# A change to a kernel

A Trainium2 kernel in raw Bass. Each change is traced through the code before it is run; then its result is given, and at the end why.

## The inputs

From the reference program:

~~~python
D_MODEL = 1024
BATCH = 1
SEQ = 1024
DEPTH = 1
DEC_BATCH = 8
DEC_SEQ = 8
PAST_LEN = 4096
PAGE_SIZE = 128
HEAD_DIM = 64
A_HEADS = 6
A_WIDTH = A_HEADS * HEAD_DIM
A_DECAY_LORA = 64
A_ICLR_LORA = 64
A_GATE_LORA = 128
A_GN_EPS = 64e-5
A_COLS = 3 * A_WIDTH + A_DECAY_LORA + A_ICLR_LORA + A_GATE_LORA
SB_HEADS = 4
SB_WIDTH = SB_HEADS * HEAD_DIM
SB_COLS = 3 * SB_WIDTH
SB_BIAS_INIT = -8.0
DIL_GROUPS = ((128, 1), (512, 4), (2048, 16))
DIL_HEADS_PER_GROUP = 2
DIL_HEADS = DIL_HEADS_PER_GROUP * len(DIL_GROUPS)
DIL_WIDTH = DIL_HEADS * HEAD_DIM
DIL_OUT_WIDTH = DIL_HEADS_PER_GROUP * HEAD_DIM
DIL_COLS = 3 * DIL_WIDTH
ALIBI_MAX_EXP = 8.0
N_BRANCHES = 3
GATE_COLS = N_BRANCHES * D_MODEL
IN_COLS = A_COLS + SB_COLS + DIL_COLS + GATE_COLS
D_FF = ((8 * D_MODEL // 3 + 127) // 128) * 128
CONV_WIDTH = 3
Q_BLOCK = 128
NORM_EPS = 1e-6
kernel_name = "hybrid_rwkv7_stickbreak_dilated_decoder_step"
~~~

The reference program's inputs, by name, type and shape:

~~~text
x_prompt: float32 [1, 1024, 1024]
x_sample: float32 [8, 8, 1024]
cache_sb_k: float32 [1, 320, 128, 4, 64]
cache_sb_v: float32 [1, 320, 128, 4, 64]
page_table: int32 [8, 32]
cache_win0: float32 [1, 8, 128, 2, 2, 64]
cache_win1: float32 [1, 8, 512, 2, 2, 64]
cache_win2: float32 [1, 8, 2048, 2, 2, 64]
state_wkv: float32 [1, 8, 6, 64, 64]
state_shift: float32 [1, 8, 1024]
state_conv: float32 [1, 8, 2, 5632]
norm_mix: float32 [1, 1024]
w_in: float32 [1, 1024, 6400]
rwkv_mu: float32 [1, 1408]
rwkv_w0: float32 [1, 384]
rwkv_w2: float32 [1, 64, 384]
rwkv_a0: float32 [1, 384]
rwkv_a2: float32 [1, 64, 384]
rwkv_g2: float32 [1, 128, 384]
rwkv_k_k: float32 [1, 384]
rwkv_k_a: float32 [1, 384]
rwkv_r_k: float32 [1, 6, 64]
rwkv_ln_w: float32 [1, 384]
rwkv_ln_b: float32 [1, 384]
sb_bias: float32 [1, 4]
w_branch_a: float32 [1, 384, 1024]
w_branch_b: float32 [1, 256, 1024]
w_branch_c: float32 [1, 128, 1024]
w_out: float32 [1, 1024, 1024]
norm_ffn: float32 [1, 1024]
w_up: float32 [1, 1024, 5632]
conv_w: float32 [1, 3, 5632]
conv_b: float32 [1, 5632]
w_down: float32 [1, 2816, 1024]
norm_final: float32 [1024]
~~~

## The kernel

This version passes the check below. Parts that the changes do not touch are left out, as marked.

~~~python
from contextlib import ExitStack, contextmanager
import numpy as np
import concourse.bass as bass
from concourse import mybir
ALU = mybir.AluOpType
ACT = mybir.ActivationFunctionType
AX = mybir.AxisListType
F32, F32R, I32 = mybir.dt.float32, mybir.dt.float32r, mybir.dt.int32
P = 128
D = 1024
KT = D // P
SEQ, NB, NQ = 1024, 8, 8
TS = NB * NQ
T = SEQ + TS
TP = T + NB
HD = 64
AH, AW = 6, 384
AT = 11
GATE_TILE, IN_TILES = 26, 50
PAIRS = 3
# ... lines 21 to 29 left out
CHUNK = 64
NU = SEQ // CHUNK + 1
LEVELS = 6
CH = ((0, 384), (384, 352), (736, 352))
# ... lines 34 to 97 left out
def high(eng, dst, src):
    return eng.tensor_copy(dst.bitcast(F32R), src)
def low(eng, dst, x, xh):
    return eng.tensor_tensor(dst.bitcast(F32R), x, xh, ALU.subtract)
def product(nc, out, w, x, start, stop):
    (wh, wl), (xh, xl) = ((t.bitcast(F32R) for t in pair) for pair in (w, x))
    nc.tensor.matmul(out, wh, xl, start=start, stop=False)
    nc.tensor.matmul(out, wh, xh, start=False, stop=False)
    return nc.tensor.matmul(out, wl, xh, start=False, stop=stop)
# ... lines 107 to 109 left out
def semaphores(g, made=()):
    made = list(made)
    def sem(name):
        made.append(g.nc.alloc_semaphore(name))
        return made[-1]
    g.sem = sem
    yield
    g.nc.clear_and_free_semaphores(made)
    g.nc.all_engine_barrier()
def build(nc, a, outs, scratch):
    with ExitStack() as ctx:
        g = Tensors()
        g.nc, g.a, g.o, g.dr = nc, a, outs, scratch
        sb = lambda name, shape, dt=F32: ctx.enter_context(nc.sbuf_tensor(name, shape, dt))
        g.ps = ctx.enter_context(nc.psum_tensor("ps", [P, 8, 512], F32))
# ... lines 125 to 130 left out
        g.inv = sb("inv", [P, TP])
        c0 = PROWS["conv_b"][0]
        g.cb = g.par[:, c0:c0 + UT]
        g.col = lambda name, i: g.par[:, PROWS[name][0] + i:PROWS[name][0] + i + 1]
        tensor = lambda name, shape: nc.sbuf_tensor(name, shape, F32)
# ... lines 136 to 174 stand in the diff
    NJ = NT + 1
    RX, RG = len(g.s_xs), 2
    tokens = lambda j: P if j < NT else TS
    with ExitStack() as ctx:
        sb = lambda name, shape, dt=F32: ctx.enter_context(nc.sbuf_tensor(f"ld_{name}", shape, dt))
        prow = sb("prow", [NPROW, P])
        cwrow = sb("cwrow", [UT, 3, P])
        crow = g.avt[0:2 * NB, :, :].rearrange("p k t -> p (k t)")[:, 0:2 * FF]
# ... lines 183 to 188 left out
        room = g.pa[:, :, :].rearrange("p k t -> p (k t)")
        xrow = room[:, 0:NJ * D].rearrange("p (i d) -> p i d", d=D)
        shrow = room[0:NB, NJ * D:(NJ + 1) * D]
        last = g.branches[0:NB + 1, 5, 0:D]
        xt = g.branches[:, 0:5, :].rearrange("p a t -> p (a t)")[:, 0:RX * D].rearrange("p (i k n) -> p i k n", i=RX, n=P)
        names = ("row", "par", "xt", "xc", "xg", "h", "l", "pt", "pc", "z", "ss", "mean", "root", "inv", "bt", "bc", "nl", "lt",
# ... lines 195 to 198 left out
        with nc.Block() as block:
            @block.sync
            def _(eng):
                def load(dst, src, sem, count):
                    eng.dma_start(dst, src).then_inc(s[sem], 16)
# ... lines 204 to 216 left out
                for j in range(NJ):
                    n = tokens(j)
                    eng.wait_ge(s["xc"], 2 * (j + 1))
                    eng.dma_start(g.dr["xt"][:, :, j * P:j * P + n], xt[:, j % RX, :, 0:n]).then_inc(g.s_xs[j % RX], 16)
                eng.wait_ge(s["lc"], 2)
                eng.dma_start(g.o["shift_prompt"][0], last[0:1, :]).then_inc(g.s_ls, 16)
                eng.dma_start(g.o["shift_sample"][0], last[1:1 + NB, :]).then_inc(g.s_ls, 16)
            @block.tensor
            def _(eng):
                eng.wait_ge(s["row"], 16 * rows[0])
                nc.tensor.transpose(g.ps[:, 4, 0:NPROW], prow[:, :], g.ident[0:NPROW, 0:NPROW]).then_inc(s["pt"], 1)
                for j in range(NJ):
                    n = tokens(j)
                    eng.wait_ge(s_x[j], 16)
                    for h in range(2):
# ... lines 232 to 239 left out
                        mm.then_inc(s["xt"], 1)
# ... lines 241 to 267 left out
            def _(eng):
# ... lines 269 to 272 left out
                for j in range(NJ):
# ... lines 274 to 276 left out
                    for h in range(2):
                        u = 2 * j + h
                        eng.wait_ge(s["xt"], u + 1)
                        if j >= RX:
                            eng.wait_ge(g.s_xs[j % RX], 16)
# ... lines 282 to 284 left out
                    nc.scalar.copy(g.xh[:, :, j * P:j * P + n].bitcast(F32R), xg[:, j % RG, :, 0:n]).then_inc(s["h"], 1)
# ... lines 286 to 291 left out
            def _(eng):
                eng.memset(ss[:, :], 1.0).then_inc(s["z"], 1)
                eng.memset(g.inv[:, T:TP], 1.0).then_inc(s["z"], 1)
                for j in range(NJ):
                    n = tokens(j)
                    eng.wait_ge(s["h"], j + 1)
                    low(eng, g.xl[:, :, j * P:j * P + n], xg[:, j % RG, :, 0:n], g.xh[:, :, j * P:j * P + n]).then_inc(s["l"], 1)
                eng.wait_ge(s["ph"], 1)
                low(eng, g.xl[:, :, T:TP], prev[:, :, :], g.xh[:, :, T:TP]).then_inc(s["l"], 1)
            @block.vector
            def _(eng):
# ... lines 303 to 306 left out
                for j in range(NJ):
# ... lines 308 to 312 left out
                    for h in range(2):
                        u = 2 * j + h
                        eng.wait_ge(s["xt"], u + 1)
# ... lines 316 to 328 left out
                high(eng, g.xh[:, :, T:TP], prev[:, :, :]).then_inc(s["ph"], 1)
# ... lines 330 to 344 left out
def a_project(g):
    nc, a, pa, V_ = g.nc, g.a, g.pa, g.nc.vector
    w = a["w_in"][0].rearrange("(k p) f -> p k f", p=P)
    R, K, V, LWA = 0, 3, 6, 9
    NJ = SEQ // P + 1
# ... lines 350 to 353 left out
    with ExitStack() as ctx:
        sb = lambda name, shape, dt=F32: ctx.enter_context(nc.sbuf_tensor(name, shape, dt))
        wt = sb("ap_wt", [P, KT, P])
        wl, wh = sb("ap_wl", [P, 2, KT, P]), sb("ap_wh", [P, 2, KT, P])
# ... lines 358 to 377 left out
        with nc.Block() as block:
            @block.sync
            def _(eng):
                for t in range(IN_TILES):
                    if t:
                        eng.wait_ge(s["ws"], t)
                    eng.dma_start(wt[:, :, :], w[:, :, t * P:(t + 1) * P]).then_inc(s["w"], 16)
# ... lines 385 to 391 left out
            def _(eng):
                for t in range(IN_TILES):
                    eng.wait_ge(s["wh"], t + 1)
                    low(eng, wl[:, t % 2], wt[:, :, :], wh[:, t % 2]).then_inc(s["ws"], 1)
            @block.tensor
            def _(eng):
# ... lines 398 to 402 left out
                def bonus(p, c, b):
                    c0, n = TILES[c]
                    nc.tensor.matmul(g.ps[:, 6 + b, 0:n], g.blk, g.at[:, p, c0:c0 + n], start=True, stop=True).then_inc(s["bs"], 1)
# ... lines 406 to 454 left out
                for t in range(IN_TILES):
                    b = t % 2
                    eng.wait_ge(s["ws"], t + 1)
# ... lines 458 to 466 left out
            def _(eng):
                def sigmoid(p, half, c, b):
                    c0, n = TILES[c]
                    dst, par = ((ld, "rwkv_w0"), (g.av[:, p, :], "rwkv_a0"))[half]
                    eng.wait_ge(s["lo"], 6 * p + 3 * half + c + 1)
                    nc.scalar.activation(dst[:, c0:c0 + n], g.ps[:, 6 + b, 0:n], ACT.Sigmoid, bias=g.col(par, p)).then_inc(s["lx"], 1)
                def prepare(p, k):
# ... lines 474 to 481 left out
                    elif k == 2:
# ... lines 483 to 487 left out
                        nc.scalar.activation(e0, pa[:, K + p, :], ACT.Square, scale=g.col("rwkv_k_k", p)).then_inc(s["kk"], 1)
# ... lines 489 to 504 left out
                    elif k == 7:
                        eng.wait_ge(s["took"], 6 * p + 3)
                        eng.dma_start(g.bonus[p], bn).then_inc(s["bn"], 16)
                        eng.wait_ge(s["r0"], p + 1)
                        nc.scalar.activation(e0, ld, ACT.Exp, scale=RATE).then_inc(s["ex"], 1)
                for t in range(AT, IN_TILES):
# ... lines 511 to 514 left out
                    eng.dma_start(g.pj[t - AT], row(t)).then_inc(s_st[t % 2], 16)
                    if t == AT:
                        eng.wait_ge(s["mix"], AT)
                        nc.scalar.activation(pa[0:HD, LWA, :], pa[0:HD, LWA, :], ACT.Tanh).then_inc(s["th"], 1)
# ... lines 519 to 524 left out
            def _(eng):
# ... lines 526 to 532 left out
                for i, sem in enumerate(g.s_xs):
                    eng.wait_ge(sem, 16 * len(range(i, SEQ // P + 1, len(g.s_xs))))
                eng.wait_ge(g.s_ls, 32)
                def weights(t):
                    if t < IN_TILES:
                        eng.wait_ge(s["w"], 16 * (t + 1))
                        if t >= 2:
                            eng.wait_ge(s["mm"], t - 1)
                        high(eng, wh[:, t % 2], wt[:, :, :]).then_inc(s["wh"], 1)
# ... lines 542 to 551 left out
                def bonus(p, c, b):
                    c0, n = TILES[c]
                    eng.wait_ge(s["bs"], 3 * p + c + 1)
                    V_.tensor_tensor(bn[:, c0:c0 + n], g.ps[:, 6 + b, 0:n], pa[:, V + p, c0:c0 + n], ALU.mult).then_inc(s["took"], 1)
# ... lines 556 to 559 left out
                def prepare(p, k):
# ... lines 561 to 580 left out
                    elif k == 4:
# ... lines 582 to 584 left out
                        V_.scalar_tensor_tensor(out=g.at[:, p, :], in0=pa[:, R + p, :], scalar=g.col("rwkv_r_k", p),
                                                in1=pa[:, K + p, :], op0=ALU.mult, op1=ALU.mult).then_inc(s["rk"], 1)
# ... lines 587 to 593 left out
                    elif k == 6:
# ... lines 595 to 597 left out
                        V_.tensor_tensor(pa[:, R + p, :], pa[:, R + p, :], e0, ALU.mult).then_inc(s["r0"], 1)
# ... lines 599 to 611 left out
                for t in range(IN_TILES):
                    weights(t + 1)
                    eng.wait_ge(s["mm"], t + 1)
                    if t >= 2:
                        eng.wait_ge(s["mix"], min(t - 1, AT))
# ... lines 617 to 624 left out
                    if t == AT:
                        k0 = PROWS["rwkv_k_a"][0]
                        V_.tensor_scalar(omk[:, :], g.par[:, k0:k0 + PAIRS], -1.0, 1.0, ALU.mult, ALU.add).then_inc(s["om"], 1)
                        link(V_.memset(nrm[TS:P, :, NJ - 1, :], 1.0))
                    prepare(*step(t))
                    if t == LAST:
                        link(V_.tensor_tensor(end[:, :, :], end[:, :, :], mid[:, :, :], ALU.subtract))
                        V_.tensor_tensor(end[:, 0:NU - 2, :], end[:, 0:NU - 2, :], mid[:, 1:NU - 1, :], ALU.add).then_inc(s["end"], 1)
# ... lines 633 to 649 left out
def delta(g, ctx):
    nc, a, pa, V_ = g.nc, g.a, g.pa, g.nc.vector
    sb = lambda name, shape, dt=F32: ctx.enter_context(nc.sbuf_tensor(f"dp_{name}", shape, dt))
# ... lines 653 to 688 left out
    with nc.Block() as block:
# ... lines 690 to 708 left out
            eng.tensor_tensor(both[:, :], g.ident[:, 0:C], g.ident[:, C:P], ALU.add).then_inc(s["id"], 1)
# ... lines 710 to 734 left out
        def _(eng):
# ... lines 736 to 887 left out
            def part(bk, lhs, rhs, sem):
# ... lines 889 to 1074 left out
def a_finish(g):
    nc, a, oa, V_ = g.nc, g.a, g.oa, g.nc.vector
    NJ = SEQ // P + 1
# ... lines 1078 to 1080 left out
        sb = lambda name, shape, dt=F32: ctx.enter_context(nc.sbuf_tensor(name, shape, dt))
# ... lines 1082 to 1196 left out
def stage_branch_b(g):
    nc = g.nc
    with ExitStack() as ctx:
        g.pk = ctx.enter_context(nc.sbuf_tensor("bs_pk", [P, 2, NB // 2, 4, 256], F32))
        g.pv0 = ctx.enter_context(nc.sbuf_tensor("bs_pv0", [P, 1, NB // 2, 4, 256], F32))
        g.pt = ctx.enter_context(nc.sbuf_tensor("bs_pt", [1, NB * NPAGE], I32))
        g.hide = ctx.enter_context(nc.sbuf_tensor("bs_hide", [P, 2, TS], I32))
        g.hot = ctx.enter_context(nc.sbuf_tensor("bs_hot", [P, SBH], F32))
        g.s_pt, g.s_bc, g.s_pv0 = g.sem("bs_pt"), g.sem("bs_c"), g.sem("bs_pv0")
        g.s_pk = [[g.sem(f"bs_pk{n}{i}") for i in range(NB // 2)] for n in range(2)]
        b_prompt(g)
        b_sample(g)
def b_prompt(g):
    nc, a, V_ = g.nc, g.a, g.nc.vector
    NT = SEQ // P
    with ExitStack() as ctx:
        sb = lambda name, shape, dt=F32: ctx.enter_context(nc.sbuf_tensor(f"bq_{name}", shape, dt))
# ... lines 1214 to 1217 left out
        at = sb("at", [P, NA, 2, 512])
        tri = sb("tri", [P, 2, P])
# ... lines 1220 to 1233 left out
        with nc.Block() as block:
# ... lines 1235 to 1322 left out
            def _(eng):
                high(eng, tri[:, 0, :], g.tri).then_inc(s["t"], 1)
                high(eng, tri[:, 1, :], g.untri).then_inc(s["t"], 1)
                for i in range(NUN):
# ... lines 1327 to 1330 left out
                    high(eng, sph[:, i % NS, :, c0:512], sp[:, i % NL, :, c0:512]).then_inc(s["sh"], 1)
                    eng.wait_ge(s["sh"], i + 1)
                    low(eng, spl[:, i % NS, :, c0:512], sp[:, i % NL, :, c0:512], sph[:, i % NS, :, c0:512]).then_inc(s["sl"], 1)
            @block.scalar
            def _(eng):
                nc.scalar.preload_act_table_set("natural_log_exp_and_others")
                for j in range(0, NT + 1, 2):
                    n = P if j < NT else TS
                    eng.wait_ge(s["kt"], j + 1)
                    nc.scalar.copy(g.kvt[0:n, j, :], g.ps[0:n, O0, :]).then_inc(s["ka"], 1)
# ... lines 1341 to 1358 left out
            def _(eng):
                V_.memset(zero[:, :], 0.0).then_inc(s["c"], 1)
                for j in range(1, NT + 1, 2):
                    eng.wait_ge(s["kt"], j + 1)
                    V_.tensor_copy(g.kvt[:, j, :], g.ps[:, O0 + 1, :]).then_inc(s["kv"], 1)
# ... lines 1364 to 1367 left out
                for i in range(NUN + 4):
# ... lines 1369 to 1391 left out
                    if 2 <= i < NUN + 2:
                        k = i - 2
                        c0 = skip(k)
                        eng.wait_ge(s["tri"], k + 1)
# ... lines 1396 to 1406 left out
def b_sample(g):
# ... lines 1408 to 1413 left out
    with ExitStack() as ctx:
        sb = lambda name, shape, dt=F32: ctx.enter_context(nc.sbuf_tensor(f"bs_{name}", shape, dt))
# ... lines 1416 to 1455 left out
        with nc.Block() as block:
# ... lines 1457 to 1586 left out
            def _(eng):
                eng.wait_ge(s["init"], 2)
                for p in range(2):
                    for e in range(2):
                        rows, h = slice(HD * e, HD * e + HD), 2 * p + e
                        V_.tensor_copy(qz[rows, p, :, NQ * h:NQ * h + NQ],
                                       g.qb[rows, p, SEQ:T].rearrange("r (b q) -> r b q", q=NQ)).then_inc(s["q"], 1)
# ... lines 1594 to 1683 left out
def stage_branch_c(g):
    nc = g.nc
    with ExitStack() as ctx:
        g.new = g.over_c[0:TS, 0:6 * P].rearrange("t (a g n) -> t a g n", a=2, g=3)
        g.s_w = [g.sem(f"cs_w{b}") for b in range(NB)]
        g.win0 = ctx.enter_context(nc.sbuf_tensor("cs_win0", [P, NB // 2, 13, 2 * P], F32))
        g.win1 = ctx.enter_context(nc.sbuf_tensor("cs_win1", [P, NB // 2, 13, 2 * P], F32))
        c_prompt(g)
        c_sample(g)
# ... lines 1693 to 1698 left out
def c_prompt(g):
    nc, a, V_, qc = g.nc, g.a, g.nc.vector, g.qc
    NT = SEQ // P
    with ExitStack() as ctx:
        sb = lambda name, shape, dt=F32: ctx.enter_context(nc.sbuf_tensor(name, shape, dt))
        jbias = sb("cq_jbias", [P, 2, 2, 384])
        bias = g.over_c[:, 6 * P:6 * P + 512].rearrange("p (e n) -> p e n", n=256)
        sc = sb("cq_sc", [P, 2, 2, 384])
# ... lines 1707 to 1731 left out
        def queries(i, x):
            kind, m = units[i]
            return (0, m) if kind == F else (1 + x // 2, ("eighth", m))
        def keys(i, x):
            kind, m = units[i]
# ... lines 1737 to 1742 left out
        with nc.Block() as block:
            @block.sync
            def _(eng):
# ... lines 1746 to 1750 left out
                def store(dst, src):
                    eng.dma_start(dst, src).then_inc(s["st"], 16)
# ... lines 1753 to 1783 left out
            def _(eng):
                def scores(i):
                    if i >= 2:
                        eng.wait_ge(s["sc"], i - 1)
                    kind, m = units[i]
                    for x in parts(i):
                        gi, kb = keys(i, x)
                        if m == 0:
                            eng.wait_ge(g.s_qc[gi], 16)
                            eng.wait_ge(g.s_qc[3 + gi], 16)
# ... lines 1794 to 1799 left out
                def fill(f):
# ... lines 1801 to 1805 left out
                    for q, (gi, m) in enumerate(tiles):
                        eng.wait_ge(g.s_qc[(3 + 3 * n if what == "new" else 6 if what == "v" else 3) + gi], 16)
# ... lines 1808 to 1833 left out
                def final(h):
                    eng.wait_ge(s["fin"], h + 1)
                    eng.wait_ge(s["sc"], NUN - 1)
# ... lines 1837 to 1852 left out
            def _(eng):
                def filled(f):
# ... lines 1855 to 1859 left out
                    else:
                        dst = vt if what == "v" else kt
# ... lines 1862 to 1869 left out
                def weights(h):
                    eng.wait_ge(s["df"], h + 1)
                    nc.scalar.activation(st[:, h, 1:3], st[:, h, 1:3], ACT.Exp).then_inc(s["e2"], 1)
# ... lines 1873 to 1875 left out
                for i in range(NUN + 2):
# ... lines 1877 to 1880 left out
                    if i < NUN:
                        kind, m = units[i]
                        eng.wait_ge(s["nm"], i + 1)
                        for e in range(2):
                            nc.scalar.activation(sc[:, i % 2, e, skip(i):width(i)], sc[:, i % 2, e, skip(i):width(i)], ACT.Exp,
                                                 bias=res[:, kind, m, P + 2 + e:P + 3 + e],
                                                 accum_out=res[:, kind, m, P + e:P + e + 1]).then_inc(s["ex"], 1)
# ... lines 1888 to 1894 left out
            def _(eng):
# ... lines 1896 to 1921 left out
                for i in range(NUN + 2):
                    if i < NUN:
                        kind, m = units[i]
# ... lines 1925 to 1928 left out
                        if m == 0:
                            eng.wait_ge(s["c" if kind == J else "cb"], 16)
                        shift = bias[:, :, c0:c1] if kind == F else jbias[:, m // 4]
                        V_.scalar_tensor_tensor(out=sc[:, k, :, c0:c1], in0=g.ps[:, 2 * k:2 * k + 2, c0:c1], scalar=HD ** -0.5,
                                                in1=shift, op0=ALU.mult, op1=ALU.add).then_inc(s["sc"], 1)
                        eng.wait_ge(s["sc"], i + 1)
                        V_.tensor_reduce(mx[:, :], sc[:, k, :, c0:c1], AX.X, ALU.max).then_inc(s["mx"], 1)
                        eng.wait_ge(s["mx"], i + 1)
                        V_.tensor_scalar(res[:, kind, m, neg], mx[:, :], -1.0, None, ALU.mult).then_inc(s["nm"], 1)
                        eng.wait_ge(s["nm"], i + 1)
                    if i >= 2:
                        kind, m = units[i - 2]
                        eng.wait_ge(s["o"], i - 1)
                        V_.tensor_copy(res[:, kind, m, values], g.ps[:, 6 + i % 2, 0:P]).then_inc(s["oe"], 1)
# ... lines 1943 to 1954 left out
def c_sample(g):
    nc, a, V_, qc = g.nc, g.a, g.nc.vector, g.qc
    STEP = (1, 4, 8)
    CLS = [(gi, r) for gi in range(3) for r in range(STEP[gi])]
    OF = (slice(0, 1), slice(1, 5), slice(5, 13))
    NC = len(CLS)
    S0 = 192
    with ExitStack() as ctx:
        sb = lambda name, shape, dt=F32: ctx.enter_context(nc.sbuf_tensor(f"cs_{name}", shape, dt))
# ... lines 1964 to 1966 left out
        over = g.over_c[:, 6 * P:]
        qf = over[:, 0:384].rearrange("p (g b e q) -> p g b e q", g=3, b=NB, e=2)
        kT = sb("kT", [P, 4, 4, P])
        hot = over[:, 384:592].rearrange("p (c n) -> p c n", n=16)
        bias = over[:, 592:592 + 3 * S0].rearrange("p (g n) -> p g n", n=S0)
        flat = kT[:, :, :, :].rearrange("p x c n -> p (x c n)")
        sc = flat[:, 0:3 * S0].rearrange("p (g n) -> p g n", n=S0)
        st = sb("st", [P, 4])
        pn = flat[0:TS, 3 * S0:3 * S0 + 3 * P].rearrange("p (g n) -> p g n", n=P)
        o = flat[:, 1024:1024 + P]
# ... lines 1977 to 1979 left out
        names = ("c", "h", "z", "q", "tp", "ta", "tv", "s", "sn", "sc", "mx", "nm", "ex", "iv", "t", "pm", "pn", "o", "ot", "of")
        s = {n: g.sem(f"cs_{n}") for n in names}
        with nc.Block() as block:
            @block.sync
            def _(eng):
# ... lines 1985 to 1990 stand in the diff
                eng.memset(qf[:, :, :, :, :], 0.0).then_inc(s["z"], 1)
            @block.tensor
            def _(eng):
                def turn(gr, x):
# ... lines 1995 to 2042 left out
            def _(eng):
# ... lines 2044 to 2053 left out
                nc.scalar.activation(sc[:, :, :], sc[:, :, :], ACT.Exp, bias=st[:, 1:2]).then_inc(s["ex"], 1)
            @block.vector
            def _(eng):
# ... lines 2057 to 2081 left out
                V_.scalar_tensor_tensor(out=sc[:, :, :], in0=g.ps[:, 0:3, 0:S0], scalar=HD ** -0.5, in1=bias[:, :, :],
                                        op0=ALU.mult, op1=ALU.add).then_inc(s["sc"], 1)
                eng.wait_ge(s["sc"], 1)
                V_.tensor_reduce(st[:, 0:1], sc[:, :, :], AX.XY, ALU.max).then_inc(s["mx"], 1)
# ... lines 2086 to 2097 left out
                V_.tensor_reduce(st[:, 2:3], sc[:, :, :], AX.XY, ALU.add).then_inc(s["iv"], 1)
# ... lines 2099 to 2103 left out
                eng.wait_ge(s["of"], 1)
                for e in range(2):
                    rows = slice(HD * e, HD * e + HD)
                    V_.tensor_copy(g.oc[rows, SEQ:T].rearrange("p (b q) -> p b q", q=NQ),
                                   g.ps[rows, 6, 0:P].rearrange("p (b e q) -> p b e q", e=2, q=NQ)[:, :, e, :])
# ... lines 2109 to 2127 stand in the diff
        with nc.Block() as block:
            @block.sync
            def _(eng):
                for n, (f, i) in enumerate(units):
                    if n >= NG:
                        eng.wait_ge(s["m"], n - NG + 1)
# ... lines 2134 to 2182 stand in the diff
                    eng.wait_ge(s["b"], n + 1)
                    eng.wait_ge(s_g[n % NG], 16 * (n // NG + 1))
                    if i == 0 and f >= 2:
                        eng.wait_ge(s["ml"], f - 1)
# ... lines 2187 to 2201 stand in the diff
    w_up = a["w_up"][0].rearrange("(k p) f -> p k f", p=P)
    w_down = a["w_down"][0].rearrange("(k p) f -> p k f", p=P)
    S0, E = 2 + SEQ, EXT - 2
    samp = lambda t, o: t[:, S0:EXT].rearrange("p (b q) -> p b q", q=NQ + 2)[:, :, o:o + NQ]
    column = lambda t, half, j: t[:, half * FT + j:half * FT + j + 1]
    columns = ((lambda t, k: t[:, k, 0:SEQ], lambda r: r[:, 0:SEQ]),
               (lambda t, k: t[:, k, SEQ:T].rearrange("p (b q) -> p b q", q=NQ), lambda r: samp(r, 0)))
    free = g.branches[:, :, :].rearrange("p a t -> p (a t)")
# ... lines 2210 to 2222 left out
    NJ = SEQ // P + 1
# ... lines 2224 to 2226 left out
    cols = (slice(0, 768), slice(768, T))
    blocks = (range(0, 6), range(6, NJ))
    chunks = lambda n: GROUPS[units[n][3]] if units[n][:2] == ("down", L) else CH
    with ExitStack() as ctx:
        sb = lambda name, shape, dt=F32: ctx.enter_context(nc.sbuf_tensor(f"fu_{name}", shape, dt))
        ah, al = sb("ah", [P, PART, T]), sb("al", [P, PART, T])
        wt, wl, wh, READY = g.wt, g.wl, g.wh, 2
# ... lines 2234 to 2237 left out
        acc = {"sq": u[:, 1, 2:2 + T], "fq": inv}
        whole = slice(0, T)
        gain, last = cv[:, 0, 0:D], cv[0:TS, 1, 0:D]
        rows = lambda j: x1[:, :, j * P:(j + 1) * P] if j < NJ - 1 else last.rearrange("p (k n) -> p k n", n=P)
        names = ("z", "mm", "ev", "wh", "ws", "sync", "pool", "vec", "sq", "ac", "xh", "xl", "sm", "mean", "root", "inv",
# ... lines 2243 to 2248 stand in the diff
                  "down": lambda i, t, h: w_down[:, parts[i][0]:parts[i][0] + parts[i][1], t * P:(t + 1) * P]}
        def ups(eng, body):
            for j in range(FT):
                body(next(i for i, (j0, nj) in enumerate(parts) if j0 <= j < j0 + nj), j)
        with nc.Block() as block:
            @block.sync
            def _(eng):
                for n, (kind, i, t, h) in enumerate(units):
                    if n < READY:
                        continue
                    if n > READY:
                        eng.wait_ge(s["ws"], n - READY)
                    eng.dma_start(wt[:, 0:width(n)], source[kind](i, t, h)).then_inc(s["w"], 16)
                for j in range(NJ):
                    eng.wait_ge(s["ya"] if j % 2 == 0 else s["yv"], j // 2 + 1)
                    dst = g.o["y_prompt"][0, j * P:(j + 1) * P, :] if j < NJ - 1 else g.o["y_sample"].rearrange("b q d -> (b q) d")
                    eng.dma_start(dst.rearrange("t (k n) -> t k n", n=P), rows(j)).then_inc(s["out"], 16)
# ... lines 2266 to 2269 left out
            def _(eng):
                def weights(n):
                    if n < NUM:
                        eng.wait_ge(s["wh"], n - READY + 1)
                        low(eng, wl[:, n % 2, 0:width(n)], wt[:, 0:width(n)], wh[:, n % 2, 0:width(n)]).then_inc(s["ws"], 1)
                def add(t, sem, at, before, base):
                    eng.wait_ge(s[sem], before + t + 1)
                    if t:
                        eng.wait_ge(s["ac"], base + t)
                        eng.tensor_tensor(acc[sem][:, at], acc[sem][:, at], sq[sem](t)[:, at], ALU.add).then_inc(s["ac"], 1)
                    else:
                        eng.tensor_copy(acc[sem][:, at], sq[sem](t)[:, at]).then_inc(s["ac"], 1)
                eng.memset(u[:, :, 0:2], 0.0).then_inc(s["z"], 1)
                eng.memset(tok[:, :], 1.0).then_inc(s["z"], 1)
                for n, (kind, i, t, h) in enumerate(units):
# ... lines 2285 to 2287 left out
                    elif kind == "up":
# ... lines 2289 to 2299 left out
                        weights(n + 2)
                        if h:
                            eng.wait_ge(s["ah"], j + 1)
                            for there, here in columns:
                                ins = low(eng, there(al, j - parts[i][0]), here(act), there(ah, j - parts[i][0]))
                            ins.then_inc(s["al"], 1)
                    else:
                        weights(n + 2)
# ... lines 2308 to 2310 left out
            def _(eng):
                def dense(n, c, c0, m, ks, xh, xl, first, last):
                    for k in ks:
                        mm = product(nc, g.ps[:, 3 * (n % 2) + c, 0:m], (wh[:, n % 2, k, :], wl[:, n % 2, k, :]),
                                     (xh[:, k, c0:c0 + m], xl[:, k, c0:c0 + m]), first and k == ks[0], last and k == ks[-1])
                    return mm
                def ready(n):
                    if n >= READY:
                        eng.wait_ge(s["ws"], n - READY + 1)
                        eng.wait_ge(s["ev"], n - 1)
# ... lines 2321 to 2327 stand in the diff
                    mm.then_inc(s["mm"], 1)
                def down(n, ks, first, last):
                    for k in ks:
                        eng.wait_ge(s["al"], parts[units[n][1]][0] + k + 1)
                        for c, (c0, m) in enumerate(chunks(n)):
# ... lines 2333 to 2335 left out
                def sums():
                    eng.wait_ge(s["ac"], KT)
                    for q, (c0, m) in enumerate(((0, 512), (512, 512), (1024, TS))):
                        if q == 2:
                            eng.wait_ge(s["mean"], 1)
                        nc.tensor.matmul(g.ps[:, 6 + q % 2, 0:m], g.ones, acc["sq"][:, c0:c0 + m], start=True, stop=True).then_inc(s["sm"], 1)
# ... lines 2342 to 2349 left out
                def turn_first(t, q):
                    eng.wait_ge(s["ev"], number["down", L, t, 0] + 1)
                    eng.wait_ge(s["te"], 2 * t + q)
                    for j in blocks[0][4 * q:4 * q + 4]:
                        mm = nc.tensor.transpose(g.ps[:, 6, (j % 4) * P:(j % 4) * P + P], x1[:, t, j * P:(j + 1) * P], g.ident)
# ... lines 2355 to 2405 left out
                            squares(0, True)
                turn_second(KT - 2)
                squares(1, False)
                turn_second(KT - 1)
# ... lines 2410 to 2415 stand in the diff
                        eng.wait_ge(s["ac"], base + t - 1)
                    nc.scalar.activation(sq[sem](t)[:, at], x1[:, t, at], ACT.Square).then_inc(s[sem], 1)
                def split(c):
                    c0, m = CH[c]
                    for k in range(KT):
                        nc.scalar.activation(mh[:, k, c0:c0 + m].bitcast(F32R), x1[:, k, c0:c0 + m], ACT.Copy,
                                             scale=g.col("norm_ffn", k)).then_inc(s["xh"], 1)
                def conv_rows(f):
# ... lines 2424 to 2430 left out
                    at = slice(f * 4 * P, (f + 1) * 4 * P)
                    eng.dma_start(g.o["conv_prompt"][0, 0][:, at], crow(f)[0:2, :]).then_inc(s_c[f % 2], 16)
                    eng.dma_start(g.o["conv_sample"][0].rearrange("b r f -> (b r) f")[:, at], crow(f)[2:CR, :]).then_inc(s_c[f % 2], 16)
                def roots(h):
                    eng.wait_ge(s["fm"], h + 1)
                    at = slice(blocks[h][0], blocks[h][-1] + 1)
# ... lines 2437 to 2479 left out
            def _(eng):
                def weights(n):
                    if n < NUM:
                        eng.wait_ge(s["w"], 16 * (n - READY + 1))
                        eng.wait_ge(s["mm"], n - 1)
                        high(eng, wh[:, n % 2, 0:width(n)], wt[:, 0:width(n)]).then_inc(s["wh"], 1)
# ... lines 2486 to 2490 left out
                def split(c):
                    c0, m = CH[c]
                    for k in range(KT):
                        eng.wait_ge(s["xh"], KT * c + k + 1)
                        V_.scalar_tensor_tensor(out=ml[:, k, c0:c0 + m].bitcast(F32R), in0=x1[:, k, c0:c0 + m],
                                                scalar=g.col("norm_ffn", k), in1=mh[:, k, c0:c0 + m], op0=ALU.mult,
                                                op1=ALU.subtract).then_inc(s["xl"], 1)
# ... lines 2498 to 2504 left out
                def turned(t, h):
                    eng.wait_ge(s["fq"], KT * h + t + 1)
                    eng.wait_ge(s["gn"], 16)
                    part = gain[:, t * P:(t + 1) * P]
                    def put(c0, nj, src):
                        V_.tensor_tensor(x1[:, t, c0:c0 + nj * P].rearrange("p (j n) -> p j n", n=P),
                                         src.rearrange("p (j n) -> p j n", n=P),
                                         part.rearrange("p (a n) -> p a n", a=1).broadcast_to([P, nj, P]), ALU.mult).then_inc(s["te"], 1)
# ... lines 2513 to 2539 left out
                def up(n, i, j, h):
# ... lines 2541 to 2545 left out
                    for c, (c0, m) in enumerate(CH):
# ... lines 2547 to 2550 left out
                    weights(n + 2)
# ... lines 2552 to 2564 left out
                        eng.wait_ge(s["sg"], j + 1)
                        V_.tensor_tensor(cv[:, 0, 0:E], sg, cv[:, 0, 0:E], ALU.mult).then_inc(s["m"], 1)
                        eng.wait_ge(s["m"], j + 1)
                        eng.wait_ge(s["cv"], 2 * j + 2)
                        V_.tensor_tensor(act[:, 0:E], cv[:, 0, 0:E], act[:, 0:E], ALU.mult).then_inc(s["act"], 1)
# ... lines 2570 to 2575 stand in the diff
                            for c in range(3):
                                split(c)
                    elif kind == "up":
                        if n == KT:
                            factor()
                        up(n, i, t, h)
                    else:
                        add(n, t)
                        weights(n + 2)
# ... lines 2585 to 2596 left out
_INS = ['x_prompt', 'x_sample', 'cache_sb_k', 'cache_sb_v', 'page_table', 'cache_win0', 'cache_win1', 'cache_win2',
        'state_wkv', 'state_shift', 'state_conv', 'norm_mix', 'w_in', 'rwkv_mu', 'rwkv_w0', 'rwkv_w2', 'rwkv_a0',
        'rwkv_a2', 'rwkv_g2', 'rwkv_k_k', 'rwkv_k_a', 'rwkv_r_k', 'rwkv_ln_w', 'rwkv_ln_b', 'sb_bias', 'w_branch_a',
        'w_branch_b', 'w_branch_c', 'w_out', 'norm_ffn', 'w_up', 'conv_w', 'conv_b', 'w_down', 'norm_final']
# ... lines 2601 to 2609 left out
def declare(nc, inputs):
# ... lines 2611 to 2619 left out
    scratch = {"xt": nc.dram_tensor("scr_xt", (P, KT, T), F32, kind="Internal").ap(),
               "xh": nc.dram_tensor("scr_xh", (P, KT, T), F32, kind="Internal").ap(),
               "xl": nc.dram_tensor("scr_xl", (P, KT, T), F32, kind="Internal").ap()}
# ... lines 2623 to 2631 left out
~~~

## The check

Each version is built for the chip and then run in the instruction-level simulator with its race detector on. The run must end, and the outputs must be finite and agree with the reference within bounds. A version can fail by a data race, a semaphore race, a deadlock, NaN or inf, wrong values, a read of memory that it has not written, or a refusal by the build. The simulator fills memory that was never written with NaN and refuses most reads of bytes that still belong to an earlier tile. The race detector takes semaphore waits and drains, with what follows from them, as order. Queue order serves between TensorE's matmuls and transposes, except in the row-tile case below; on another engine it does not order a compute instruction's write after an earlier compute instruction's read, whatever the distance. It also counts as data races, when nothing orders them, two engines on one PSUM bank and 32-partition quadrant, reads included; two matmuls from different row tiles of one tiling mode into one bank and quadrant; and two Pool instructions in which different Q7 cores both read or both write the same 16 partitions, the cores being counted from each operand's start partition. A wait on an engine's compute instruction covers its earlier compute instructions. Most reads of SBUF or PSUM bytes last written under another tensor's name are refused, padding included.

## Change 1, to the kernel above

~~~diff
--- before.py
+++ after.py
@@ -136,39 +136,44 @@
         g.pj = nc.dram_tensor("scr_pj", (IN_TILES - AT, P, T), F32, kind="Internal").ap()
         with tensor("o", [P, 6, T]) as g.branches:
             g.oa, g.ob, g.oc = g.branches[:, 0:3, :], g.branches[:, 3:5, :], g.branches[:, 5, :]
+            lasting = ExitStack()
             with tensor("aux", [P, 3, P]) as g.aux:
                 g.blk, g.tri, g.untri = (g.aux[:, i, :] for i in range(3))
-                with tensor("pa", [P, AT, T]) as g.pa:
-                    flat = g.pa[:, :, :].rearrange("p k t -> p (k t)")
-                    g.qb, g.qc = g.pa[:, 0:6, :], g.pa[:, 0:9, :]
-                    g.kvt = flat[:, 6 * T:6 * T + 9 * 512].rearrange("p (j n) -> p j n", n=512)
-                    g.over = flat[:, 6 * T + 9 * 512:]
-                    g.over_c = flat[:, 9 * T:]
-                    kept = [nc.alloc_semaphore(f"kept{n}") for n in range(15)]
-                    g.s_qb, g.s_qc = kept[0:6], kept[6:15]
-                    with tensor("avt", [P, 2 * PAIRS, T]) as g.avt, \
-                            tensor("sc", [P, NU - 1, PAIRS]) as g.sc, tensor("scs", [P, PAIRS, NB]) as g.scs:
-                        g.av, g.at = g.avt[:, 0:PAIRS, :], g.avt[:, PAIRS:2 * PAIRS, :]
-                        g.bonus = nc.dram_tensor("scr_bn", (PAIRS, P, T), F32, kind="Internal").ap()
-                        with semaphores(g), tensor("xl_a", [P, KT, TP]) as g.xl, tensor("xh_a", [P, KT, TP]) as g.xh:
-                            g.s_xs = [g.sem(f"s_xs{i}") for i in range(5)]
-                            g.s_ls = g.sem("s_ls")
-                            stage_load(g)
-                            a_project(g)
-                        with semaphores(g):
-                            with ExitStack() as inner:
-                                delta(g, inner)
-                            a_finish(g)
+                g.pa = lasting.enter_context(nc.sbuf_tensor("pa", [P, AT, T], F32, side="right"))
+                flat = g.pa[:, :, :].rearrange("p k t -> p (k t)")
+                g.qb, g.qc = g.pa[:, 0:6, :], g.pa[:, 0:9, :]
+                g.kvt = flat[:, 6 * T:6 * T + 9 * 512].rearrange("p (j n) -> p j n", n=512)
+                g.over = flat[:, 6 * T + 9 * 512:]
+                g.over_c = flat[:, 9 * T:]
+                kept = [nc.alloc_semaphore(f"kept{n}") for n in range(15)]
+                g.s_qb, g.s_qc = kept[0:6], kept[6:15]
+                g.wb = g.pa[:, 0:6, 0:KT * P].rearrange("p o (f n) -> p o f n", n=P)
+                g.s_wb = [nc.alloc_semaphore(f"kept_wb{o}") for o in range(6)]
+                with tensor("avt", [P, 2 * PAIRS, T]) as g.avt, \
+                        tensor("sc", [P, NU - 1, PAIRS]) as g.sc, tensor("scs", [P, PAIRS, NB]) as g.scs:
+                    g.av, g.at = g.avt[:, 0:PAIRS, :], g.avt[:, PAIRS:2 * PAIRS, :]
+                    g.bonus = nc.dram_tensor("scr_bn", (PAIRS, P, T), F32, kind="Internal").ap()
+                    with semaphores(g), tensor("xl_a", [P, KT, TP]) as g.xl, tensor("xh_a", [P, KT, TP]) as g.xh:
+                        g.s_xs = [g.sem(f"s_xs{i}") for i in range(5)]
+                        g.s_ls = g.sem("s_ls")
+                        stage_load(g)
+                        a_project(g)
                     with semaphores(g):
-                        stage_branch_b(g)
-                    with semaphores(g, kept):
-                        stage_branch_c(g)
-            with tensor("mh", [P, KT, T]) as mh, tensor("ml", [P, KT, T]) as ml, tensor("x1", [P, KT, T]) as x1, \
-                    tensor("fu_wt", [P, KT, P]) as g.wt, tensor("fu_wl", [P, 2, KT, P]) as g.wl, tensor("fu_wh", [P, 2, KT, P]) as g.wh:
+                        with ExitStack() as inner:
+                            delta(g, inner)
+                        a_finish(g)
                 with semaphores(g):
-                    stage_merge(g, mh, ml, x1)
-                with semaphores(g):
-                    stage_out_ffn(g, mh, ml, x1)
+                    stage_branch_b(g)
+                with semaphores(g, kept):
+                    stage_branch_c(g)
+            with tensor("mh", [P, KT, T]) as mh, tensor("ml", [P, KT, T]) as ml, tensor("fu_wt", [P, KT, P]) as g.wt, \
+                    tensor("fu_wl", [P, 2, KT, P]) as g.wl, tensor("fu_wh", [P, 2, KT, P]) as g.wh:
+                with semaphores(g, g.s_wb):
+                    stage_merge(g, mh, ml)
+                lasting.close()
+                with tensor("x1", [P, KT, T]) as x1:
+                    with semaphores(g):
+                        stage_out_ffn(g, mh, ml, x1)
 def stage_load(g):
     nc, a, V_ = g.nc, g.a, g.nc.vector
     NT = SEQ // P
@@ -1985,6 +1990,9 @@
                 eng.dma_start(hot[:, :, :], a["c_cls"]).then_inc(s["h"], 16)
                 load_windows(g, eng, g.win1, g.s_w, (NB - 3, NB - 1))
                 eng.dma_start(bias[:, :, :], a["c_sbias"]).then_inc(s["c"], 16)
+                for o, (x, k) in enumerate((x, k) for i, x in enumerate("abc") for k in range(3 - i)):
+                    eng.dma_start(g.wb[:, o].rearrange("p f n -> p (f n)"),
+                                  a[f"w_branch_{x}"][0, k * P:(k + 1) * P, :]).then_inc(g.s_wb[o], 16)
             @block.gpsimd
             def _(eng):
                 eng.memset(qm[:, :, :, :], 0.0).then_inc(s["z"], 1)
@@ -2109,19 +2117,17 @@
 EXT = 2 + SEQ + NB * (NQ + 2)
 PART = 6
 CR = 2 + 2 * NB
-def stage_merge(g, mh, ml, x1):
+def stage_merge(g, mh, ml):
     nc, a, V_ = g.nc, g.a, g.nc.vector
-    wbr = [a[f"w_branch_{x}"][0].rearrange("(k p) (f n) -> p k f n", p=P, n=P) for x in "abc"]
+    w_out = a["w_out"][0].rearrange("(k p) f -> p k f", p=P)
+    wb = g.wb
     NG = 4
     with ExitStack() as ctx:
         sb = lambda name, shape, dt=F32: ctx.enter_context(nc.sbuf_tensor(name, shape, dt))
-        wb = sb("wb", [P, 2, 6, P])
         gate = sb("mg_gate", [P, NG, T])
         acc = sb("mg_acc", [P, 2, T])
         part = sb("mg_part", [P, T])
-        s = {n: g.sem(f"mg_{n}") for n in ("b", "m", "add", "mh", "ml", "x1", "w", "wh", "ws")}
-        s_b = [g.sem(f"mg_b{i}") for i in range(2)]
-        w_out = a["w_out"][0].rearrange("(k p) f -> p k f", p=P)
+        s = {n: g.sem(f"mg_{n}") for n in ("b", "m", "add", "mh", "ml", "w", "wh", "ws")}
         s_g = [g.sem(f"mg_g{i}") for i in range(NG)]
         first_tile = (0, 3, 5)
         units = [(f, i) for f in range(KT) for i in range(3)]
@@ -2134,49 +2140,42 @@
                     eng.dma_start(gate[:, n % NG, :], g.pj[GATE_TILE - AT + KT * i + f]).then_inc(s_g[n % NG], 16)
                     if n == 5:
                         eng.dma_start(g.wt[:, :, :], w_out[:, :, 0:P]).then_inc(s["w"], 16)
-                    if 2 * KT - 2 <= n < 3 * KT - 2:
-                        t = n - (2 * KT - 2)
-                        eng.dma_start(x1[:, t, :], g.dr["xt"][:, t, :]).then_inc(s["x1"], 16)
-                    if n == 11:
+                    if n == 14:
                         eng.wait_ge(s["ws"], 1)
                         eng.dma_start(g.wt[:, :, :], w_out[:, :, P:2 * P]).then_inc(s["w"], 16)
-                eng.wait_ge(s["x1"], 16 * KT)
             @block.gpsimd
             def _(eng):
                 for f in range(KT):
                     eng.wait_ge(s["mh"], f + 1)
                     low(eng, ml[:, f, :], acc[:, f % 2, :], mh[:, f, :]).then_inc(s["ml"], 1)
-                    if f in (2, 4):
-                        eng.wait_ge(s["wh"], f // 2)
-                        low(eng, g.wl[:, f // 2 - 1], g.wt[:, :, :], g.wh[:, f // 2 - 1]).then_inc(s["ws"], 1)
+                    if f in (2, 5):
+                        eng.wait_ge(s["wh"], 1 + f // 5)
+                        low(eng, g.wl[:, f // 5], g.wt[:, :, :], g.wh[:, f // 5]).then_inc(s["ws"], 1)
             @block.tensor
             def _(eng):
                 for n, (f, i) in enumerate(units):
                     if n >= 2:
                         eng.wait_ge(s["m"], n - 1)
-                    if i == 0:
-                        eng.wait_ge(s_b[f % 2], 48 * (f // 2 + 1))
                     for c, (c0, m) in enumerate(CH):
                         for k in range(3 - i):
                             o = first_tile[i] + k
-                            mm = nc.tensor.matmul(g.ps[:, 3 * (n % 2) + c, 0:m], wb[:, f % 2, o, :], g.branches[:, o, c0:c0 + m],
+                            if f == 0 and c == 0:
+                                eng.wait_ge(g.s_wb[o], 16)
+                            mm = nc.tensor.matmul(g.ps[:, 3 * (n % 2) + c, 0:m], wb[:, o, f, :], g.branches[:, o, c0:c0 + m],
                                                   start=(k == 0), stop=(k == 2 - i))
                     mm.then_inc(s["b"], 1)
+                eng.wait_ge(s["m"], 3 * KT - 1)
+                eng.wait_ge(s["ws"], 1)
+                for c, (c0, m) in enumerate(CH):
+                    for k in range(KT - 1):
+                        eng.wait_ge(s["ml"], k + 1)
+                        product(nc, g.ps[:, c, 0:m], (g.wh[:, 0, k, :], g.wl[:, 0, k, :]),
+                                (mh[:, k, c0:c0 + m], ml[:, k, c0:c0 + m]), k == 0, False)
             @block.scalar
             def _(eng):
-                def weights(f):
-                    if f >= 2:
-                        eng.wait_ge(s["b"], 3 * (f - 1))
-                    for i in range(3):
-                        at = slice(first_tile[i], first_tile[i] + 3 - i)
-                        eng.dma_start(wb[:, f % 2, at, :], wbr[i][:, :, f, :]).then_inc(s_b[f % 2], 16)
-                weights(0)
-                weights(1)
                 for f in range(KT):
                     eng.wait_ge(s["add"], 2 * f + 2)
                     nc.scalar.copy(mh[:, f, :].bitcast(F32R), acc[:, f % 2, :]).then_inc(s["mh"], 1)
-                    if f + 2 < KT:
-                        weights(f + 2)
             @block.vector
             def _(eng):
                 for n, (f, i) in enumerate(units):
@@ -2187,15 +2186,15 @@
                     if i == 2 or i == 1 and f:
                         eng.wait_ge(s["add"], 2 * f + i - 1)
                     for c, (c0, m) in enumerate(CH):
-                        dst = (acc[:, f % 2] if i == 0 else part)[:, c0:c0 + m]
+                        dst = (acc[:, f % 2, :] if i == 0 else part)[:, c0:c0 + m]
                         ins = V_.tensor_tensor(dst, gate[:, n % NG, c0:c0 + m], g.ps[:, 3 * (n % 2) + c, 0:m], ALU.mult)
                     ins.then_inc(s["m"], 1)
                     if i:
                         eng.wait_ge(s["m"], n + 1)
                         V_.tensor_tensor(acc[:, f % 2, :], acc[:, f % 2, :], part[:, :], ALU.add).then_inc(s["add"], 1)
-                    if i == 2 and f in (1, 3):
-                        eng.wait_ge(s["w"], 16 * (f // 2 + 1))
-                        high(eng, g.wh[:, f // 2], g.wt[:, :, :]).then_inc(s["wh"], 1)
+                    if i == 2 and f in (1, 4):
+                        eng.wait_ge(s["w"], 16 * (1 + f // 4))
+                        high(eng, g.wh[:, f // 4], g.wt[:, :, :]).then_inc(s["wh"], 1)
 def stage_out_ffn(g, mh, ml, x1):
     nc, a, V_ = g.nc, g.a, g.nc.vector
     w_out = a["w_out"][0].rearrange("(k p) f -> p k f", p=P)
@@ -2243,6 +2242,8 @@
                  "st", "t0", "t1", "cv", "sg", "m", "act", "ah", "al", "co", "ct", "cc", "co2",
                  "w", "gn", "tr", "te", "fq", "fa", "fs", "fm", "fr", "fi", "ya", "yv", "out")
         s = {n: g.sem(f"fu_{n}") for n in names}
+        KEPT = ((0, 1), (1, 3), (3, KT))
+        s_i = [g.sem(f"fu_i{i}") for i in range(len(KEPT))]
         s_c = [g.sem(f"fu_c{i}") for i in range(2)]
         source = {"out": lambda i, t, h: w_out[:, :, t * P:(t + 1) * P],
                   "up": lambda i, j, h: w_up[:, :, h * FF + j * P:h * FF + (j + 1) * P],
@@ -2321,7 +2322,7 @@
                 def full(n):
                     ready(n)
                     for c, (c0, m) in enumerate(CH):
-                        for k in range(KT):
+                        for k in range(KT) if n else (KT - 1,):
                             if n == KT:
                                 eng.wait_ge(s["xl"], KT * c + k + 1)
                             mm = dense(n, c, c0, m, [k], mh, ml, k == 0, k == KT - 1)
@@ -2410,6 +2411,10 @@
                 squares(1, True)
             @block.scalar
             def _(eng):
+                for i, (k0, k1) in enumerate(KEPT):
+                    if i == 2:
+                        eng.wait_ge(s["w"], 16)
+                    eng.dma_start(x1[:, k0:k1, :], g.dr["xt"][:, k0:k1, :]).then_inc(s_i[i], 16)
                 def square(t, n, sem, at, base):
                     eng.wait_ge(s["ev"], n + 1)
                     if t >= 2:
@@ -2570,6 +2575,7 @@
                 eng.wait_ge(s["z"], 2)
                 for n, (kind, i, t, h) in enumerate(units):
                     if kind == "out":
+                        eng.wait_ge(s_i[next(i for i, (k0, k1) in enumerate(KEPT) if k0 <= t < k1)], 16)
                         add(n, t)
                         weights(n + 2)
                         if t == KT - 1:
~~~

### Trace

1. The hunks, in order.
 - build: `pa` becomes `side="right"` in the stack `lasting`. It gains the view `g.wb` (tiles 0 to 5, columns 0 to 1023) and six semaphores `g.s_wb`. It closes after the merge, and `x1` is allocated only then.
 - c_sample sync: six DMAs of branch weights into `g.wb`.
 - stage_merge: `wb`, `s_b`, `x1` and the scalar loads go. The second `wt` load moves to n=14, the splits move to f in (2, 5) and (1, 4), and the tensor queue adds a partial product into banks 0 to 2.
 - vector merge: `acc[:, f % 2, :]` and the new split trips.
 - stage_out_ffn: `KEPT`, `s_i`, the unit 0 matmul with k=7 only, scalar loads of `x1`, and a vector wait on `s_i`.

2. Space in the merge, per partition. `o` is 26112, `mh` and `ml` 69632, `wt`/`wl`/`wh` 20480, `gate` 17408, `acc` 8704, `part` 4352 and `pa` 11·1088·4 = 47872. The sum is 194560. The ffn stage, which fits already, holds at least 26112+69632+34816+20480+52224 = 203264 beside the same base tensors. The merge is therefore smaller by 8704 bytes or more. The ffn total is unchanged, because `pa` is released before `x1`. The earlier stages hold the same tensors, on two sides instead of one. `aux` leaves the left side while `pa` stays on the right, so each side still unwinds last in, first out. Whether `sbuf_tensor` takes `side` is not visible; nothing printed speaks against it.

3. Do the new DMAs overwrite live data in `pa`? They go out in the c_sample block with no wait. `g.wb` covers columns 0 to 1023 of tiles 0 to 5; sample columns are 1024 to 1087, outside it. `over_c` begins at 9·T, outside it too. So `qf`, `hot`, `bias` and `g.new` are not touched. The prompt columns of `qc` are read by c_prompt, whose Block ends before this one opens. The loads that filled `qc` are awaited in c_prompt through `g.s_qc[gi]`, `[3 + gi]` and `[6 + gi]`. The c_sample reads in lines 1995 to 2042 are left out; the printed output goes to `g.oc[rows, SEQ:T]`, and sample work on `qc` needs only the sample columns.

4. Are shape and order of the weights right? The generator gives a0, a1, a2, b0, b1, c0 for o = 0 to 5. `first_tile = (0, 3, 5)` and `3 - i` tiles match that, and so do the branch tiles `oa` 0:3, `ob` 3:5, `oc` 5. The source is rows k·128 to k·128+127 by 1024 columns; the destination is 1024 contiguous elements per partition. `wb[:, o, f, :]` is then columns f·128 onward, as `wbr` had it. The loop name `o` is local to the sync function, which is printed whole and uses no outer `o`. The bytes are written and read under the name `pa`.

5. Could the semaphores of those DMAs be cleared in flight? `semaphores(g, kept)` clears its 15 kept ones and stage c's own, not `kept_wb`. The merge context takes `g.s_wb`. Tensor waits each at 16 in the trips f=0, c=0: o=0,1,2 at n=0, o=3,4 at n=1, o=5 at n=2. Each semaphore has one DMA, so 16 means all has landed, as the Trainium skill's DMA page states. The clear follows those waits and the end of the Block.

6. Merge weights, traced for a cycle. Sync issues `wt` for tile 0 at n=5. Vector at n=5 (f=1, i=2) waits `w` 16 and makes `wh[0]`. Its gate trips need sync only up to n=5, and the `wt` DMA follows that gate with no wait. Pool at f=2 waits `wh` 1 and makes `wl[0]`, `ws` 1. Sync at n=14 has waited `m` 11, sends gate 14, then waits `ws` 1, which needs `add` 6 (n=8) only. Vector at n=14 (f=4, i=2) waits `w` 32 after its gate; sync has already passed to that DMA. Pool at f=5 waits `wh` 1 + 5//5 = 2 and writes `wl[1]`. Vector at f=5, i=0 waits `ml` 4, at f=6 `ml` 5, at f=7 `ml` 6; none depends on the Pool step that comes after `ml` 6. No cycle appears. The overwrite of `wt` at n=14 follows `ws` 1, and that follows both reads of tile 0. The waits on `w` at 16 and 32 are separated by `ws` 1, so no mixed increments meet them.

7. The removed scalar block took `s_b` and its waits with it. Its buffer is gone, and the weights now stay resident, so no reuse wait is missing.

8. The partial product. Unit n=22 (f=7, i=1) uses banks 0 to 2, and n=23 uses 3 to 5. `eng.wait_ge(s["m"], 3 * KT - 1)` is 23, so vector has finished reading n=22. Vector then reads only banks 3 to 5 while tensor writes 0 to 2: no shared bank. `ws` 1 covers `wl[0]` and, through Pool's wait on `wh`, `wh[0]`. `ml` k+1 for k=0 to 6 covers `ml[k]` and, through Pool's `mh` wait, `mh[k]`. Scalar may be writing `mh[:, 7]` at the time, which is other bytes. The start flag falls on k=0 in each of the three banks.

9. Does the sum survive into ffn? `for k in range(KT) if n else (KT - 1,)` parses as a conditional iterable. For n=0 it gives k=7, with `first` false and `last` true. The Trainium skill's PSUM page says a matmul without the first flag adds where the written bit is set, and that vector and scalar accesses do not change the bits. Banks 0 to 2 had all columns 0:m set by the partial, with the same `CH`. Semaphore clears do not touch PSUM. Unit 1 works in banks 3 to 5; unit 2 starts banks 0 to 2 again after `ev` 1. The tensor dispatch in lines 2355 to 2405 is left out; the printed part names nothing ahead of unit 0.

10. The `x1` loads in ffn. Groups (0,1), (1,3), (3,8) give t=0, t=1,2 and t=3..7, one semaphore each. Vector waits for the group before `add(n, t)`, and everything else reads `x1` after that. Before group 2, scalar waits `w` 16. Sync sends unit 2's `wt` without a wait, so this is satisfied; the next increment needs `ws` 1, which needs vector to have seen 16. Vector's `add(0)` needs group 0 only, already issued. The destination overlays tiles of the merge or of earlier stages, all last used before the Block and `semaphores` barriers. `dr["xt"]` was stored and awaited through `g.s_xs` in a_project.

11. Weighing. No data race, cycle, semaphore mix or space fault follows from the printed lines. The riskiest new access is unit 0's start-less matmul onto a sum left by the previous stage. It is closed by the partial's own k=0 start after `m` 23 and by unit 1 using other banks. Next is the unwaited load over `pa` prompt columns, closed by c_prompt's Block end and the column split at 1024. The remaining doubts are unprinted c_sample reads and the `side` argument. The forecast is a pass.

Verdict before the run: it passes the check (chance of passing: 83 in 100).

### Result

The version passed the check.

## Why change 1 passed

A near version read memory that it had not written, or went out of bounds:

~~~text
RuntimeError: Attempt to read data for sbuf tensor x1 (id: 104) accessed memory that's potentially conflicting with
  - pa (line 139, 
~~~

From that version to this one (the hunks that bear on the fault; 4 others are left out):

~~~diff
--- before.py
+++ after.py
@@ -137,40 +137,42 @@
         with tensor("o", [P, 6, T]) as g.branches:
             g.oa, g.ob, g.oc = g.branches[:, 0:3, :], g.branches[:, 3:5, :], g.branches[:, 5, :]
-            with tensor("pa", [P, AT, T]) as g.pa:
-                with tensor("aux", [P, 3, P]) as g.aux:
-                    g.blk, g.tri, g.untri = (g.aux[:, i, :] for i in range(3))
-                    flat = g.pa[:, :, :].rearrange("p k t -> p (k t)")
-                    g.qb, g.qc = g.pa[:, 0:6, :], g.pa[:, 0:9, :]
-                    g.kvt = flat[:, 6 * T:6 * T + 9 * 512].rearrange("p (j n) -> p j n", n=512)
-                    g.over = flat[:, 6 * T + 9 * 512:]
-                    g.over_c = flat[:, 9 * T:]
-                    kept = [nc.alloc_semaphore(f"kept{n}") for n in range(15)]
-                    g.s_qb, g.s_qc = kept[0:6], kept[6:15]
-                    g.wb = g.pa[:, 0:6, 0:KT * P].rearrange("p o (f n) -> p o f n", n=P)
-                    g.s_wb = [nc.alloc_semaphore(f"kept_wb{o}") for o in range(6)]
-                    with tensor("avt", [P, 2 * PAIRS, T]) as g.avt, \
-                            tensor("sc", [P, NU - 1, PAIRS]) as g.sc, tensor("scs", [P, PAIRS, NB]) as g.scs:
-                        g.av, g.at = g.avt[:, 0:PAIRS, :], g.avt[:, PAIRS:2 * PAIRS, :]
-                        g.bonus = nc.dram_tensor("scr_bn", (PAIRS, P, T), F32, kind="Internal").ap()
-                        with semaphores(g), tensor("xl_a", [P, KT, TP]) as g.xl, tensor("xh_a", [P, KT, TP]) as g.xh:
-                            g.s_xs = [g.sem(f"s_xs{i}") for i in range(5)]
-                            g.s_ls = g.sem("s_ls")
-                            stage_load(g)
-                            a_project(g)
-                        with semaphores(g):
-                            with ExitStack() as inner:
-                                delta(g, inner)
-                            a_finish(g)
+            lasting = ExitStack()
+            with tensor("aux", [P, 3, P]) as g.aux:
+                g.blk, g.tri, g.untri = (g.aux[:, i, :] for i in range(3))
+                g.pa = lasting.enter_context(nc.sbuf_tensor("pa", [P, AT, T], F32, side="right"))
+                flat = g.pa[:, :, :].rearrange("p k t -> p (k t)")
+                g.qb, g.qc = g.pa[:, 0:6, :], g.pa[:, 0:9, :]
+                g.kvt = flat[:, 6 * T:6 * T + 9 * 512].rearrange("p (j n) -> p j n", n=512)
+                g.over = flat[:, 6 * T + 9 * 512:]
+                g.over_c = flat[:, 9 * T:]
+                kept = [nc.alloc_semaphore(f"kept{n}") for n in range(15)]
+                g.s_qb, g.s_qc = kept[0:6], kept[6:15]
+                g.wb = g.pa[:, 0:6, 0:KT * P].rearrange("p o (f n) -> p o f n", n=P)
+                g.s_wb = [nc.alloc_semaphore(f"kept_wb{o}") for o in range(6)]
+                with tensor("avt", [P, 2 * PAIRS, T]) as g.avt, \
+                        tensor("sc", [P, NU - 1, PAIRS]) as g.sc, tensor("scs", [P, PAIRS, NB]) as g.scs:
+                    g.av, g.at = g.avt[:, 0:PAIRS, :], g.avt[:, PAIRS:2 * PAIRS, :]
+                    g.bonus = nc.dram_tensor("scr_bn", (PAIRS, P, T), F32, kind="Internal").ap()
+                    with semaphores(g), tensor("xl_a", [P, KT, TP]) as g.xl, tensor("xh_a", [P, KT, TP]) as g.xh:
+                        g.s_xs = [g.sem(f"s_xs{i}") for i in range(5)]
+                        g.s_ls = g.sem("s_ls")
+                        stage_load(g)
+                        a_project(g)
                     with semaphores(g):
-                        stage_branch_b(g)
-                    with semaphores(g, kept):
-                        stage_branch_c(g)
-            with tensor("x1", [P, KT, T]) as x1, tensor("fu_wt", [P, KT, P]) as g.wt, \
-                    tensor("mh", [P, KT, T]) as mh, tensor("ml", [P, KT, T]) as ml, \
+                        with ExitStack() as inner:
+                            delta(g, inner)
+                        a_finish(g)
+                with semaphores(g):
+                    stage_branch_b(g)
+                with semaphores(g, kept):
+                    stage_branch_c(g)
+            with tensor("mh", [P, KT, T]) as mh, tensor("ml", [P, KT, T]) as ml, tensor("fu_wt", [P, KT, P]) as g.wt, \
                     tensor("fu_wl", [P, 2, KT, P]) as g.wl, tensor("fu_wh", [P, 2, KT, P]) as g.wh:
                 with semaphores(g, g.s_wb):
-                    stage_merge(g, mh, ml, x1)
-                with semaphores(g):
-                    stage_out_ffn(g, mh, ml, x1)
+                    stage_merge(g, mh, ml)
+                lasting.close()
+                with tensor("x1", [P, KT, T]) as x1:
+                    with semaphores(g):
+                        stage_out_ffn(g, mh, ml, x1)
 def stage_load(g):
     nc, a, V_ = g.nc, g.a, g.nc.vector
@@ -2116,15 +2118,15 @@
 PART = 6
 CR = 2 + 2 * NB
-HEAD = 3
-def stage_merge(g, mh, ml, x1):
+def stage_merge(g, mh, ml):
     nc, a, V_ = g.nc, g.a, g.nc.vector
     w_out = a["w_out"][0].rearrange("(k p) f -> p k f", p=P)
-    wb, acc = x1[:, 0:6, 0:KT * P].rearrange("p o (f n) -> p o f n", n=P), x1[:, 6:8, :]
+    wb = g.wb
     NG = 4
     with ExitStack() as ctx:
         sb = lambda name, shape, dt=F32: ctx.enter_context(nc.sbuf_tensor(name, shape, dt))
         gate = sb("mg_gate", [P, NG, T])
+        acc = sb("mg_acc", [P, 2, T])
         part = sb("mg_part", [P, T])
-        s = {n: g.sem(f"mg_{n}") for n in ("b", "m", "add", "mh", "ml", "w", "wh", "ws", "x1")}
+        s = {n: g.sem(f"mg_{n}") for n in ("b", "m", "add", "mh", "ml", "w", "wh", "ws")}
         s_g = [g.sem(f"mg_g{i}") for i in range(NG)]
         first_tile = (0, 3, 5)
~~~

The easiest place to break is the weights' path across a stage boundary. c_sample writes them into `g.wb`, a view of `pa`, and stage_merge reads them in a later context. The line that keeps this right is `wb = g.wb`. With it, `pa` is entered on `lasting` and closed only after stage_merge, so the bytes are written and read under one live name.

The near version wrote `g.wb` the same way but read `wb = x1[:, 0:6, 0:KT * P]...`, after the `with` of `pa` had ended and `x1` had been allocated first after `o`, where `pa` had begun. Both rows are T wide, so the view probably named the same bytes under another name. The message says a read of `x1` conflicts with `pa`; the instruction is not named, and is likely the first branch matmul. The deciding rule is the check's own: most reads of bytes last written under another tensor's name are refused. The near version's values on a chip were not run.

The carried sum also holds. Tensor waits for `3 * KT - 1`, which is 23, starts banks 0 to 2 at k=0, and unit 0 adds only k=7. By the PSUM page, a matmul without the first flag adds where the written bit is set.

The trace in hindsight. The forecast was right. Step 4 decided it, with the bytes "written and read under the name `pa`", helped by step 2 on the release of `pa` before `x1`. Step 11 ranked the carried PSUM sum and the load over prompt columns above this name question, which is where the near version failed. Recounted: 194560 bytes in the merge, 203264 as the ffn floor, 8704 between them, `m` 23 and `ws` 1 agree with the code. Step 2 rested on an unseen `side` argument, step 3 on unprinted c_sample reads and step 9 on the unprinted tensor dispatch. The pass settles these three for this build and the simulator, not for the chip.

To carry over. When a prefetch fills a buffer that a later stage reads, check that the reader uses the same tensor name and that this tensor stays allocated until the last read; most reads of the prefetched bytes at an equal address under a new tensor are refused by this check.
